# A change to a kernel

A Trainium2 kernel in Tile for eight cores. Each change is traced through the code before it is run; then its result is given, and at the end why.

## The inputs

From the reference program:

~~~python
D_MODEL = 2048
BATCH = 1
SEQ = 512
DEPTH = 1
HEAD_DIM = 64
A_HEADS = 8
A_WIDTH = A_HEADS * HEAD_DIM
DILATED_PAIRS = ((128, 1), (512, 4), (2048, 16))
B_WIDTH = 512
CONV_WIDTH = 31
C_Q_HEADS = 16
C_KV_HEADS = 2
C_WIDTH = C_Q_HEADS * HEAD_DIM
C_WINDOW = 128
MIX_WIDTH = A_WIDTH + B_WIDTH + C_WIDTH
IN_WIDTHS = (A_WIDTH, A_WIDTH, A_WIDTH,
             B_WIDTH, B_WIDTH,
             C_WIDTH, C_KV_HEADS * HEAD_DIM, C_KV_HEADS * HEAD_DIM)
IN_WIDTH = sum(IN_WIDTHS)
D_FF = -(-(8 * D_MODEL) // (3 * 256)) * 256
BLOCK = 128
EPS = 1e-6
kernel_name = "hybrid_dilated_conformer_swa_sink_block"
_drawn_inputs = setup_float32
def setup_float32(seed: int = 0) -> dict:
    key = jax.random.key(0)
    ks = jax.random.split(key, 17)
    f32 = jnp.float32
    nrm = lambda k, shp: jax.random.normal(k, shp, dtype=f32)
    return {
        "x": nrm(ks[0], (BATCH, SEQ, D_MODEL)),
        "norm1_g": 1.0 + 0.02 * nrm(ks[1], (DEPTH, D_MODEL)),
        "w_in": nrm(ks[2], (DEPTH, D_MODEL, IN_WIDTH)) * D_MODEL ** -0.5,
        "a_q_g": 1.0 + 0.02 * nrm(ks[3], (DEPTH, HEAD_DIM)),
        "a_k_g": 1.0 + 0.02 * nrm(ks[4], (DEPTH, HEAD_DIM)),
        "conv_w": nrm(ks[5], (DEPTH, CONV_WIDTH, B_WIDTH)) * CONV_WIDTH ** -0.5,
        "conv_b": 0.02 * nrm(ks[6], (DEPTH, B_WIDTH)),
        "conv_ln_g": 1.0 + 0.02 * nrm(ks[7], (DEPTH, B_WIDTH)),
        "conv_ln_b": 0.02 * nrm(ks[8], (DEPTH, B_WIDTH)),
        "c_q_g": 1.0 + 0.02 * nrm(ks[9], (DEPTH, HEAD_DIM)),
        "c_k_g": 1.0 + 0.02 * nrm(ks[10], (DEPTH, HEAD_DIM)),
        "c_sinks": 0.5 * nrm(ks[11], (DEPTH, C_Q_HEADS)),
        "w_out": nrm(ks[12], (DEPTH, MIX_WIDTH, D_MODEL)) * MIX_WIDTH ** -0.5,
        "norm2_g": 1.0 + 0.02 * nrm(ks[13], (DEPTH, D_MODEL)),
        "w_gate": nrm(ks[14], (DEPTH, D_MODEL, D_FF)) * D_MODEL ** -0.5,
        "w_up": nrm(ks[15], (DEPTH, D_MODEL, D_FF)) * D_MODEL ** -0.5,
        "w_down": nrm(ks[16], (DEPTH, D_FF, D_MODEL)) * D_FF ** -0.5,
    }
def setup_float32(seed=0):
    import zlib
    import numpy as np
    out = dict(_drawn_inputs(seed))
    spreads = {}
    factors = {'norm1_g': 6.191,
     'a_q_g': 8.0,
     'a_k_g': 8.0,
     'conv_b': 17.287,
     'conv_ln_g': 35.366,
     'conv_ln_b': 36.42,
     'c_q_g': 8.0,
     'c_k_g': 8.0,
     'c_sinks': 200.0,
     'norm2_g': 12.438}
    for name, (base, spread) in spreads.items():
        noise = np.random.default_rng([zlib.crc32(name.encode()), seed]).standard_normal(out[name].shape)
        drawn = base * np.exp(spread * noise) if base else spread * noise
        out[name] = __import__('jax').numpy.asarray(drawn.astype(out[name].dtype))
    for name, factor in factors.items():
        out[name] = (out[name] * factor).astype(out[name].dtype)
    return out
def setup_inputs():
    return {k: jnp.asarray(v).astype(jnp.bfloat16) for k, v in setup_float32(0).items()}
~~~

## The kernel

This version passes the check below.

~~~python
import contextlib
import numpy as np
import ml_dtypes
import concourse.bass as bass
from concourse import mybir
BF = mybir.dt.bfloat16
F32 = mybir.dt.float32
FR = mybir.dt.float32r
A = mybir.AluOpType
AF = mybir.ActivationFunctionType
AX = mybir.AxisListType
EPS = 1e-6
NEG = -1e30
GROUP = [list(range(8))]
ALL = ("core_a", "core_b", "hbm")
def input_shard_spec():
    return {
        "conv_w": (None, None, ALL),
        "conv_b": (None, ALL),
        "conv_ln_g": (None, ALL),
        "conv_ln_b": (None, ALL),
        "c_sinks": (None, ALL),
        "w_out": (None, None, ALL),
        "norm2_g": (None, ALL),
        "w_gate": (None, None, ALL),
        "w_up": (None, None, ALL),
        "w_down": (None, None, ALL),
    }
def _tables():
    i = np.arange(128)[:, None]
    j = np.arange(128)[None, :]
    ident = (i == j).astype(np.float32)
    ident2 = (i % 64 == np.arange(64)[None, :]).astype(np.float32)
    blk = (i // 64 == j // 64).astype(np.float32) / 64.0
    def mult(dist):
        m = ((dist >= 0) & (dist <= 128)).astype(np.float32)
        m += ((dist >= 0) & (dist % 4 == 0))
        m += ((dist >= 0) & (dist % 16 == 0))
        return m
    mC = [np.where((128 * d + i - j >= 0) & (128 * d + i - j <= 127), 0.0, NEG) for d in (1, 0)]
    ms = [mult(128 * d + i - j) for d in (3, 2, 1, 0)]
    ln = [np.where(m > 0, np.log(np.maximum(m, 1)), NEG).astype(np.float32) for m in ms]
    hi = [m.astype(ml_dtypes.bfloat16).astype(np.float32) for m in ln]
    lo = [np.where(m > 0, a - b, 0.0) for m, a, b in zip(ms, ln, hi)]
    t1 = np.concatenate([ident, ident2, blk], 1)
    t2 = np.concatenate(mC + hi + lo, 1)
    return t1.astype(ml_dtypes.bfloat16), t2.astype(ml_dtypes.bfloat16)
def kernel(tc, ins, outs):
    nc = tc.nc
    V, S, G, T = nc.vector, nc.scalar, nc.gpsimd, nc.tensor
    out = outs[0]
    t1np, t2np = _tables()
    t1d = nc.inline_tensor(t1np, name="tab1")
    t2d = nc.inline_tensor(t2np, name="tab2")
    dep_info = mybir.DependencyInfo(mybir.DependencyClass.Sync, mybir.DependencyReason.DATA)
    def after(a, b):
        tc.add_manual_dep(a.ins, b.ins.name, dep_info)
    cst = tc.sbuf_pool(name="cst", bufs=1)
    main = tc.sbuf_pool(name="main", bufs=1)
    wk = tc.sbuf_pool(name="wk", bufs=2)
    stack = contextlib.ExitStack()
    psp = tc.psum_pool(name="psp", bufs=8)
    order = tc.manual_schedule(engines={mybir.EngineType.Activation, mybir.EngineType.PE, mybir.EngineType.DVE})
    with cst as cp, main as mp, wk as wp, psp as pp, order:
        def bank():
            return pp.tile([128, 512], F32, name="bank", tag="bank")
        def bankb():
            return pp.tile([128, 1024], BF, name="bankb", tag="bank")
        t1 = cp.tile([128, 320], BF, name="t1")
        ident, ident2, blk = t1[:, 0:128], t1[:, 128:192], t1[:, 192:320]
        identr = cp.tile([128, 128], FR, name="identr")
        ones = cp.tile([128, 128], BF, name="ones")
        onesf = cp.tile([128, 128], F32, name="onesf")
        g1 = cp.tile([128, 16], F32, name="g1")
        vec = cp.tile([128, 8], F32, name="vec")
        ckg = cp.tile([128, 64], BF, name="ckg")
        sink = cp.tile([128, 2], BF, name="sink")
        qs = cp.tile([128, 2], F32, name="qs")
        skf = cp.tile([128, 2], F32, name="skf")
        nsk = cp.tile([128, 2], F32, name="nsk")
        wo = mp.tile([128, 2, 8, 256], BF, name="wo")
        wgu = mp.tile([128, 16, 1408], BF, name="wgu")
        xs = mp.tile([128, 4, 256], BF, name="xs")
        mixAB = [mp.tile([128, 256], BF, name=f"mixAB{h}") for h in range(2)]
        mixC = [mp.tile([128, 256], BF, name=f"mixC{h}") for h in range(2)]
        gAB = [mp.tile([128, 8, 256], BF, name=f"gAB{h}") for h in range(2)]
        gC = [mp.tile([128, 8, 256], BF, name=f"gC{h}") for h in range(2)]
        x1 = mp.tile([128, 2, 512], BF, name="x1")
        x1g = [mp.tile([128, 2, 256], BF, name=f"x1g{h}") for h in range(2)]
        gX = [mp.tile([128, 8, 512], BF, name=f"gX{h}") for h in range(2)]
        st1 = [mp.tile([1, 512], F32, name=f"st1{h}") for h in range(2)]
        gst1 = [mp.tile([8, 512], F32, name=f"gst1{h}") for h in range(2)]
        st2 = [mp.tile([1, 256], F32, name=f"st2{h}") for h in range(2)]
        gst2 = [mp.tile([8, 256], F32, name=f"gst2{h}") for h in range(2)]
        RB = [mp.tile([128, 256], F32, name=f"RB{h}") for h in range(2)]
        gA = [[mp.tile([128, 8, 256], BF, name=f"gA0{i}") for i in range(5)], []]
        gL = [mp.tile([128, 4, 256], BF, name="gL0"), None]
        cur = [None, 0]
        def bcast(dst, src, pattern="R p f -> S p R f", sizes=None):
            cc = cur[0]
            s = cc.sems[cur[1]]
            cur[1] += 1
            inc = cc.remote_dma_broadcast_einops(dst, src, remote_sem=s, repeat=pattern, sizes=sizes)
            cc.wait_inc(s, inc, acquire=[dst])
        def sigmoid(dst, src, tmp):
            V.tensor_scalar(tmp, src, -43.0, None, A.max)
            S.activation(tmp, tmp, AF.Exp, scale=-1.0)
            S.activation(tmp, tmp, AF.Ln, bias=1.0)
            S.activation(dst, tmp, AF.Exp, scale=-1.0)
        def fill(g, n):
            r = None
            for _ in range(n):
                r = next(g, None)
            return r
        def drain(g):
            r = None
            for v in g:
                r = v
            return r
        hooks = {}
        def gate_up(hf):
            gx = gX[hf][:].rearrange("p r (m c) -> p (r m) c", m=2)
            def finish(i, pg):
                pgv = pg[:].rearrange("p (t c) -> p t c", t=2)
                np_ = 128 if i < 5 else 64
                gu = wp.tile([128, 2, 256], BF, name="gu")
                if i < 5:
                    V.tensor_tensor(gu[:], pgv, RB[hf][:].unsqueeze(1).to_broadcast([128, 2, 256]), A.mult)
                else:
                    V.tensor_tensor(gu[0:64, 0, :], pg[0:64, 0:256], RB[hf][0:64, :], A.mult)
                    V.tensor_tensor(gu[0:64, 1, :], pg[64:128, 0:256], RB[hf][64:128, :], A.mult)
                sg = wp.tile([128, 256], F32, name="sg", tag="sg")
                sgv = sg[0:np_, :]
                sigmoid(sgv, gu[0:np_, 0, :], sgv)
                yield
                yield
                yield
                yield
                yield
                at = wp.tile([128, 256], BF, name="at")
                V.tensor_tensor(gu[0:np_, 0, :], gu[0:np_, 0, :], gu[0:np_, 1, :], A.mult)
                done = V.tensor_tensor(at[0:np_, :], gu[0:np_, 0, :], sgv, A.mult)
                if i < 5:
                    bcast(gA[hf][i][:], at[:])
                else:
                    bcast(gL[hf][:], at[0:64, :], "R (q a) f -> S (R q) a f", {"a": 4})
                for f in hooks.get((hf, i), ()):
                    after(f, done)
            fin = iter(())
            for i in range(6):
                pg = bank()
                n = 0
                for t in range(2 if i < 5 else 1):
                    c0 = t * 768 + i * 128 if i < 5 else 640
                    for k in range(16):
                        T.matmul(pg[:, t * 256:(t + 1) * 256], wgu[:, k, c0:c0 + 128], gx[:, k, :], start=k == 0, stop=k == 15)
                        n += 1
                        if n % 2 == 0:
                            next(fin, None)
                        yield
                drain(fin)
                fin = finish(i, pg)
            drain(fin)
            yield
        coll = tc.collective(
            replica_groups=GROUP,
            shared_outs=[t[:] for t in gAB + gC + gst1 + gX + gst2 + gA[0] + [gL[0]]],
            sems=18,
        )
        with tc.sbuf_pool(name="early", bufs=1) as ep, coll as cc:
            cur[:] = [cc, 0]
            hT = ep.tile([128, 16, 512], BF, name="hT")
            w = ep.tile([128, 16, 576], BF, name="w")
            t2 = ep.tile([128, 1280], BF, name="t2")
            mskC, mskH, mskL = t2[:, 0:256], t2[:, 256:768], t2[:, 768:1280]
            g1s = ep.tile([16, 128], BF, name="g1s")
            stg = ep.tile([32, 128], BF, name="stg")
            cw = ep.tile([32, 64], BF, name="cw")
            w2 = ep.tile([128, 16], F32, name="w2")
            Wd = ep.tile([128, 16, 64], BF, name="Wd")
            hp = ep.tile([128, 544], BF, name="hp")
            ss = ep.tile([128, 4], F32, name="ss")
            ssp = ep.tile([128, 4], F32, name="ssp")
            msx = ep.tile([128, 4], F32, name="msx")
            e2x = ep.tile([128, 4], F32, name="e2x")
            rs = ep.tile([128, 4], F32, name="rs")
            kss = ep.tile([128, 4], F32, name="kss")
            dgE = ep.tile([128, 4, 128], BF, name="dgE")
            qA = ep.tile([64, 512], FR, name="qA")
            kA = ep.tile([64, 512], FR, name="kA")
            qC = ep.tile([64, 2, 512], FR, name="qC")
            kC = ep.tile([64, 512], FR, name="kC")
            vA = ep.tile([128, 4, 64], BF, name="vA")
            vC = ep.tile([128, 4, 64], BF, name="vC")
            ckn = ep.tile([128, 4, 64], FR, name="ckn")
            xh = [t[:].rearrange("p (r k) c -> p r (k c)", r=2) for t in gX]
            def x(rb, c0, c1):
                return xh[rb // 2][:, rb % 2, c0:c1]
            S.dma_start(out=t1[:], in_=t1d[:, :])
            S.dma_start(out=g1s[:], in_=ins["norm1_g"][0].rearrange("(k p) -> k p", p=128))
            G.memset(stg[:], 0.0)
            G.memset(cw[:], 0.0)
            V.memset(ones[:], 1.0)
            V.memset(onesf[:], 1.0)
            V.memset(hp[:], 0.0)
            pid = nc.sync.partition_id()
            kv = nc.sync.snap(pid // 4)
            xv = ins["x"][0]
            xr = xv.rearrange("(r p) c -> p r c", p=128)
            wi = ins["w_in"][0].rearrange("(k p) c -> p k c", p=128)
            def load_w(c0, off, n, k0=0, k1=16):
                nc.sync.dma_start(out=w[:, k0:k1, c0:c0 + n], in_=wi[:, k0:k1, bass.ds(off, n)])
            def load_x(c0, c1):
                for h in range(2):
                    nc.sync.dma_start(out=xh[h][:, :, c0:c1], in_=xr[:, h * 2:h * 2 + 2, c0:c1])
            load_x(0, 512)
            load_x(512, 1024)
            load_w(0, 1536 + pid * 64, 64, 0, 8)
            load_w(64, 2048 + pid * 64, 64, 0, 8)
            load_x(1024, 1536)
            load_x(1536, 2048)
            load_w(0, 1536 + pid * 64, 64, 8, 16)
            load_w(64, 2048 + pid * 64, 64, 8, 16)
            G.dma_start(out=cw[0:31, :], in_=ins["conv_w"][0])
            G.dma_start(out=sink[:], in_=ins["c_sinks"][0:1, :].to_broadcast([128, 2]))
            G.dma_start(out=stg[0:2, :], in_=ins["norm2_g"][0].rearrange("(k p) -> k p", p=128))
            def small(q, row, c0, nm):
                q.dma_start(out=stg[row:row + 1, c0:c0 + 64], in_=ins[nm][0:1, :])
            small(G, 4, 0, "conv_b")
            small(G, 5, 0, "conv_ln_g")
            small(G, 6, 0, "conv_ln_b")
            load_w(128, 2560 + pid * 128, 128, 0, 8)
            load_w(128, 2560 + pid * 128, 128, 8, 16)
            small(nc.sync, 3, 0, "c_q_g")
            small(nc.sync, 3, 64, "c_q_g")
            small(nc.sync, 2, 0, "a_q_g")
            small(nc.sync, 2, 64, "a_k_g")
            nc.sync.dma_start(out=ckg[:], in_=ins["c_k_g"][0:1, :].to_broadcast([128, 64]))
            load_w(256, 1024 + pid * 64, 64)
            load_w(320, 3712 + kv * 64, 64)
            load_w(384, 3584 + kv * 64, 64)
            load_w(448, pid * 64, 64)
            load_w(512, 512 + pid * 64, 64)
            nc.sync.dma_start(out=t2[:], in_=t2d[:, :])
            wov = ins["w_out"][0]
            nc.sync.dma_start(out=wo[:, 1, :, :], in_=wov[1024:2048, :].rearrange("(r p) c -> p r c", p=128))
            nc.sync.dma_start(out=xs[:], in_=xr[:, :, bass.ds(pid * 256, 256)])
            nc.sync.dma_start(out=wo[0:64, 0, :, :], in_=wov[0:512, :].rearrange("(r p) c -> p r c", p=64))
            nc.sync.dma_start(out=wo[64:128, 0, :, :], in_=wov[512:1024, :].rearrange("(r p) c -> p r c", p=64))
            wgv = ins["w_gate"][0].rearrange("(k p) c -> p k c", p=128)
            wuv = ins["w_up"][0].rearrange("(k p) c -> p k c", p=128)
            gu2 = []
            for kc in range(2):
                k8 = slice(kc * 8, kc * 8 + 8)
                nc.sync.dma_start(out=wgu[:, k8, 0:256], in_=wgv[:, k8, 0:256])
                gu2.append(nc.sync.dma_start(out=wgu[:, k8, 768:1024], in_=wuv[:, k8, 0:256]))
            gu2 = []
            for kc in range(4):
                k4 = slice(kc * 4, kc * 4 + 4)
                gu2.append(nc.sync.dma_start(out=wgu[:, k4, 256:704], in_=wgv[:, k4, 256:704]))
                gu2.append(nc.sync.dma_start(out=wgu[:, k4, 1024:1408], in_=wuv[:, k4, 256:640]))
            gu2.append(nc.sync.dma_start(out=wgu[:, :, 704:768], in_=wuv[:, :, 640:704]))
            def paced(inst, n=1):
                for _ in range(n):
                    if gu2:
                        after(gu2.pop(0), inst)
            S.preload_act_table_set("natural_log_exp_and_others")
            pv = bankb()
            T.transpose(pv[:, 0:16], g1s[:, :], ident[0:16, 0:16])
            V.tensor_copy(g1[:], pv[:, 0:16])
            ug = bank()
            for c in range(4):
                for j in range(2):
                    pb = bankb()
                    for i in range(2):
                        k = c * 4 + j * 2 + i
                        for rb in range(4):
                            T.transpose(pb[:, i * 512 + rb * 128:i * 512 + (rb + 1) * 128], x(rb, k * 128, (k + 1) * 128), ident)
                    for i in range(2):
                        k = c * 4 + j * 2 + i
                        if i == 0:
                            V.tensor_scalar(hT[:, k, :], pb[:, 0:512], g1[:, k:k + 1], None, A.mult)
                        else:
                            S.activation(hT[:, k, :], pb[:, 512:1024], AF.Copy, scale=g1[:, k:k + 1])
                if c < 3:
                    V.scalar_tensor_tensor(x(3, c * 512, c * 512 + 512), x(3, c * 512, c * 512 + 512), 1.0, x(3, c * 512, c * 512 + 512), A.mult, A.mult,
                                           accum_out=ssp[:, c:c + 1])
                if c == 1:
                    for k in range(8):
                        T.matmul(ug[:], w[:, k, 0:128], hT[:, k, :], start=k == 0, stop=False)
            S.activation(x(0, 0, 2048), x(0, 0, 2048), AF.Square, accum_out=ss[:, 0:1])
            V.scalar_tensor_tensor(x(1, 0, 2048), x(1, 0, 2048), 1.0, x(1, 0, 2048), A.mult, A.mult, accum_out=ss[:, 1:2])
            def row_stats(h):
                c = slice(h * 2, h * 2 + 2)
                V.tensor_scalar(msx[:, c], ss[:, c], 1.0 / 2048, EPS, A.mult, A.add)
                S.activation(rs[:, c], msx[:, c], AF.Ln)
                S.activation(rs[:, c], rs[:, c], AF.Exp, scale=-0.5)
                V.tensor_scalar(e2x[:, c], msx[:, c], EPS, None, A.mult)
                V.tensor_tensor(dgE[:, c, :], ident.unsqueeze(1).to_broadcast([128, 2, 128]), e2x[:, c].unsqueeze(2).to_broadcast([128, 2, 128]), A.mult)
            row_stats(0)
            for k in range(8, 16):
                T.matmul(ug[:], w[:, k, 0:128], hT[:, k, :], start=False, stop=k == 15)
            def proj(c0, n0, n1):
                ps = bank()
                for k in range(16):
                    yield T.matmul(ps[:, 0:n1 - n0], w[:, k, c0:c0 + 128], hT[:, k, n0:n1], start=k == 0, stop=k == 15)
                yield ps
            def vck(h2):
                pr = bank()
                prv = pr[:, 0:384].rearrange("p (b c) -> p b c", b=2)
                for b in range(2):
                    rb = h2 * 2 + b
                    for k in range(16):
                        yield T.matmul(prv[:, b, :], hT[:, k, rb * 128:(rb + 1) * 128], w[:, k, 256:448], start=k == 0, stop=k == 15)
                yield prv
            def conv(h):
                yp = bank()
                for i in range(16):
                    yield T.matmul(yp[0:64, 0:256], Wd[:, i, :], hp[:, h * 256 + 2 * i:h * 256 + 2 * i + 256], start=i == 0, stop=i == 15)
                yield yp
            pc = proj(128, 0, 512)
            fill(pc, 8)
            tp_ = bankb()
            T.transpose(tp_[0:64, 32:64], cw[:, :], ident[0:32, 0:32])
            T.transpose(tp_[:, 0:32], stg[:, :], ident[0:32, 0:32])
            V.tensor_scalar(w2[0:64, :], tp_[0:64, 32:64:2], 1.0, None, A.mult)
            V.tensor_scalar(w2[64:128, :], tp_[0:64, 33:64:2], 1.0, None, A.mult)
            G.tensor_tensor(Wd[:], ident2.unsqueeze(1).to_broadcast([128, 16, 64]),
                            w2[:].unsqueeze(2).to_broadcast([128, 16, 64]), A.mult)
            V.tensor_copy(vec[:], tp_[:, 0:8])
            wb = {}
            def gate_a(h):
                c = slice(h * 256, h * 256 + 256)
                dgR = wa.tile([128, 2, 128], F32, name="dgR", tag="f1k", bufs=4)
                V.tensor_tensor(dgR[:], ident.unsqueeze(1).to_broadcast([128, 2, 128]), rs[:, h * 2:h * 2 + 2].unsqueeze(2).to_broadcast([128, 2, 128]), A.mult)
                rsb = bank()
                T.matmul(rsb[:, 0:256], onesf[:], dgR[:].rearrange("p a b -> p (a b)"), start=True, stop=True)
                RSB = wa.tile([128, 256], F32, name="RSB", tag="f1k", bufs=4)
                S.copy(RSB[:], rsb[:, 0:256])
                ugs = wa.tile([128, 256], F32, name="ugs", tag="f1k", bufs=4)
                V.tensor_tensor(ugs[:], ug[:, c], RSB[:], A.mult)
                th = wa.tile([64, 256], F32, name="th", tag="t64")
                sigmoid(th[:], ugs[64:128, :], th[:])
                wb[h] = ugs, th
            def gate_b(h):
                ugs, th = wb.pop(h)
                V.tensor_tensor(hp[0:64, 30 + h * 256:30 + h * 256 + 256], th[:], ugs[0:64, :], A.mult)
                a, b = (0, 286) if h == 0 else (285, 543)
                V.tensor_copy(hp[64:128, a:b], hp[0:64, a + 1:b + 1])
            wa = stack.enter_context(tc.sbuf_pool(name="wa", bufs=2, reuse_waits="tile"))
            gate_a(0)
            S.activation(x(2, 0, 2048), x(2, 0, 2048), AF.Square, accum_out=ss[:, 2:3])
            V.scalar_tensor_tensor(x(3, 1536, 2048), x(3, 1536, 2048), 1.0, x(3, 1536, 2048), A.mult, A.mult, accum_out=ssp[:, 3:4])
            V.tensor_reduce(ss[:, 3:4], ssp[:], AX.X, A.add)
            fill(pc, 8)
            psC = fill(pc, 1)
            V.tensor_scalar(qs[:], vec[:, 2:4], 0.125, None, A.mult)
            V.tensor_copy(identr[:], ident)
            V.tensor_copy(skf[:], sink[:])
            V.tensor_scalar(nsk[:], sink[:], -1.0, None, A.mult)
            gate_b(0)
            def sq_of(ps, c):
                sq = wa.tile([128, 256], BF, name="sq")
                S.activation(sq[:], ps[:, c], AF.Square)
                return sq
            def norm_stat(sq, h):
                mp_ = bank()
                T.matmul(mp_[:, 0:256], ones[:], dgE[:, h * 2:h * 2 + 2, :].rearrange("p a b -> p (a b)"), start=True, stop=False)
                T.matmul(mp_[:, 0:256], blk, sq[:], start=False, stop=True)
                r = wa.tile([128, 256], F32, name="qr", tag="f1k", bufs=4)
                S.activation(r[:], mp_[:, 0:256], AF.Ln)
                S.activation(r[:], r[:], AF.Exp, scale=-0.5)
                return r
            def qC_norm(h, r):
                c = slice(h * 256, h * 256 + 256)
                for e in range(2):
                    hs = slice(e * 64, e * 64 + 64)
                    V.scalar_tensor_tensor(qC[:, e, c], psC[hs, c], qs[hs, 1:2], r[hs, :], A.mult, A.mult)
            def qkA_norm(h, ps, r):
                c = slice(h * 256, h * 256 + 256)
                V.scalar_tensor_tensor(qA[:, c], ps[0:64, 0:256], qs[0:64, 0:1], r[0:64, :], A.mult, A.mult)
                V.scalar_tensor_tensor(kA[:, c], ps[64:128, 0:256], vec[64:128, 2:3], r[64:128, :], A.mult, A.mult)
            def ck_norm(h2, prv):
                for b in range(2):
                    rb = h2 * 2 + b
                    ks = wa.tile([128, 64], BF, name="ks")
                    S.activation(ks[:], prv[:, b, 128:192], AF.Square, accum_out=kss[:, rb:rb + 1])
                kh = kss[:, h2 * 2:h2 * 2 + 2]
                V.scalar_tensor_tensor(kh, kh, 1.0 / 64, e2x[:, h2 * 2:h2 * 2 + 2], A.mult, A.add)
                S.activation(kh, kh, AF.Ln)
                S.activation(kh, kh, AF.Exp, scale=-0.5)
                for b in range(2):
                    rb = h2 * 2 + b
                    V.scalar_tensor_tensor(ckn[:, rb, :], prv[:, b, 128:192], kss[:, rb:rb + 1], ckg[:], A.mult, A.mult)
            def ck_T(h2):
                kp = bank()
                for b in range(2):
                    T.matmul(kp[0:64, b * 128:(b + 1) * 128], ckn[:, h2 * 2 + b, :], identr[:], start=True, stop=True)
                S.copy(kC[:, h2 * 256:h2 * 256 + 256], kp[0:64, 0:256])
            def v_copy(h2, prv):
                for b in range(2):
                    rb = h2 * 2 + b
                    V.tensor_scalar(vC[:, rb, :], prv[:, b, 64:128], rs[:, rb:rb + 1], None, A.mult)
                    V.tensor_scalar(vA[:, rb, :], prv[:, b, 0:64], rs[:, rb:rb + 1], None, A.mult)
            ys = {}
            def conv_stat(h, yp):
                y = wa.tile([64, 256], BF, name="y")
                ysq = wa.tile([64, 256], BF, name="ysq", bufs=1)
                V.tensor_scalar(y[:], yp[0:64, 0:256], vec[0:64, 4:5], None, A.add)
                V.tensor_tensor(ysq[:], y[:], y[:], A.mult)
                ys[h] = y, ysq
            def conv_send(h):
                sp = bank()
                for j, t in enumerate(ys[h]):
                    T.matmul(sp[0:1, j * 256:(j + 1) * 256], ones[0:64, 0:1], t[:], start=True, stop=True)
                S.copy(st1[h][:], sp[0:1, :])
                bcast(gst1[h][:], st1[h][:], "R p f -> S (R p) f")
            ln = {}
            def ln_a(h):
                mu = bank()
                T.matmul(mu[0:64, :], onesf[0:8, 0:64], gst1[h][:], start=True, stop=True)
                mus = wa.tile([64, 256], F32, name="mus", tag="t64")
                var = wa.tile([64, 256], F32, name="var", tag="t64")
                V.tensor_scalar(mus[:], mu[0:64, 0:256], 1.0 / 512, None, A.mult)
                V.tensor_tensor(var[:], mus[:], mus[:], A.mult)
                V.scalar_tensor_tensor(var[:], mu[0:64, 256:512], 1.0 / 512, var[:], A.mult, A.subtract)
                V.tensor_scalar(var[:], var[:], 0.0, EPS, A.max, A.add)
                S.activation(var[:], var[:], AF.Ln)
                S.activation(var[:], var[:], AF.Exp, scale=-0.5)
                ln[h] = mus, var
            def ln_b(h):
                mus, var = ln[h]
                V.tensor_tensor(mus[:], ys[h][0][:], mus[:], A.subtract)
                V.tensor_tensor(mus[:], mus[:], var[:], A.mult)
                V.tensor_scalar(mus[:], mus[:], vec[0:64, 5:6], vec[0:64, 6:7], A.mult, A.add)
                sigmoid(var[:], mus[:], var[:])
            def ln_c(h):
                mus, var = ln[h]
                V.tensor_tensor(mixAB[h][64:128, :], mus[:], var[:], A.mult)
                bcast(gAB[h][64:128, :, :], mixAB[h][64:128, :])
            class Unit:
                def __init__(self, qb, dil):
                    self.qb, self.dil = qb, dil
                    self.H = 1 if dil else 2
                    self.k0 = 0 if dil else max(qb - 1, 0)
                    self.nk = (qb + 1 - self.k0) * 128
                def scores(self):
                    qb, nk, k0 = self.qb, self.nk, self.k0
                    self.sp = sp = bank()
                    if self.dil:
                        T.matmul(sp[:, 0:nk], ident, mskH[:, 512 - nk:512], start=True, stop=False)
                        T.matmul(sp[:, 0:nk], ident, mskL[:, 512 - nk:512], start=False, stop=False)
                        T.matmul(sp[:, 0:nk], qA[:, qb * 128:(qb + 1) * 128], kA[:, 0:nk], start=False, stop=True)
                        return
                    for h in range(2):
                        T.matmul(sp[:, h * nk:(h + 1) * nk], ident, mskC[:, 256 - nk:256], start=h == 0, stop=False, skip_group_check=True)
                    for h in range(2):
                        T.matmul(sp[:, h * nk:(h + 1) * nk], qC[:, h, qb * 128:(qb + 1) * 128], kC[:, k0 * 128:k0 * 128 + nk],
                                 start=False, stop=h == 1, skip_group_check=True)
                def exps(self):
                    H, nk, tag = self.H, self.nk, "CA"[self.dil]
                    spv = self.sp[:, 0:H * nk].rearrange("p (h c) -> p h c", h=H)
                    negM = wa.tile([128, H], F32, name="negM" + tag)
                    V.tensor_reduce(negM[:], spv, AX.X, A.max, negate=True)
                    if not self.dil:
                        V.tensor_tensor(negM[:], negM[:], nsk[:], A.min)
                        self.es = es = wa.tile([128, H], F32, name="es")
                        V.tensor_tensor(es[:], negM[:], skf[:], A.add)
                    self.P = wa.tile([128, H, 512 // H], BF, name="P" + tag, tag="P", bufs=3)
                    self.den = wa.tile([128, H], F32, name="den" + tag)
                    for h in range(H):
                        S.activation(self.P[:, h, 0:nk], spv[:, h, :], AF.Exp, bias=negM[:, h:h + 1], accum_out=self.den[:, h:h + 1])
                    if not self.dil:
                        S.activation(es[:], es[:], AF.Exp)
                def diag(self):
                    H, den = self.H, self.den
                    if not self.dil:
                        V.tensor_tensor(den[:], den[:], self.es[:], A.add)
                    V.reciprocal(den[:], den[:])
                    self.dg = wa.tile([128, H, 128], BF, name="dg" + "CA"[self.dil])
                    for h in range(H):
                        V.tensor_scalar(self.dg[:, h, :], ident, den[:, h:h + 1], None, A.mult)
                def turn(self):
                    H, nkb = self.H, self.nk // 128
                    tp = bank()
                    for kb in range(nkb):
                        for h in range(H):
                            o = (kb * H + h) * 128
                            T.matmul(tp[:, o:o + 128], self.P[:, h, kb * 128:(kb + 1) * 128], self.dg[:, h, :], start=True, stop=True)
                    self.pT = wa.tile([128, 512], BF, name="pT" + "CA"[self.dil], tag="pT", bufs=3)
                    n = nkb * H * 128
                    if self.dil:
                        paced(V.tensor_copy(self.pT[:, 0:n], tp[:, 0:n]))
                    else:
                        paced(S.copy(self.pT[:, 0:n], tp[:, 0:n]))
                def values(self, op):
                    n, H, nkb = self.H * 128, self.H, self.nk // 128
                    c = (self.qb % 2) * n
                    vv = vA if self.dil else vC
                    for kb in range(nkb):
                        T.matmul(op[0:64, c:c + n], vv[:, self.k0 + kb, :], self.pT[:, kb * n:kb * n + n], start=kb == 0, stop=kb == nkb - 1)
            def outC(hf, op):
                opv = op[0:64, :].rearrange("p (b h c) -> p h b c", b=2, h=2)
                for h in range(2):
                    V.tensor_copy(mixC[hf][h * 64:h * 64 + 64, :].rearrange("p (b c) -> p b c", b=2), opv[:, h])
                bcast(gC[hf][:], mixC[hf][:])
            def outA(hf, op):
                V.tensor_copy(mixAB[hf][0:64, :], op[0:64, 0:256])
                bcast(gAB[hf][0:64, :, :], mixAB[hf][0:64, :])
            po = {}
            def o_windowed(hf):
                p = po[hf] = bank()
                for m in range(2):
                    pm = p[:, m * 256:(m + 1) * 256]
                    for b in range(2):
                        T.matmul(pm[:, b * 128:(b + 1) * 128], xs[:, hf * 2 + b, m * 128:(m + 1) * 128], ident, start=m + b == 0, stop=False, skip_group_check=True)
                for m in range(2):
                    pm = p[:, m * 256:(m + 1) * 256]
                    for k in range(8):
                        yield T.matmul(pm, wo[:, 1, k, m * 128:(m + 1) * 128], gC[hf][:, k, :], start=False, stop=False, skip_group_check=True)
            def o_rest(hf):
                for m in range(2):
                    pm = po[hf][:, m * 256:(m + 1) * 256]
                    for k in range(8):
                        yield T.matmul(pm, wo[:, 0, k, m * 128:(m + 1) * 128], gAB[hf][:, k, :], start=False, stop=m == 1 and k == 7, skip_group_check=True)
            def x1_send(hf):
                pv_ = po[hf][:].rearrange("p (m c) -> p m c", m=2)
                i_ = V.tensor_tensor(x1g[hf][:], pv_, vec[:, 0:2].unsqueeze(2).to_broadcast([128, 2, 256]), A.mult)
                bcast(gX[hf][:], x1g[hf][:].rearrange("p m r -> p (m r)"))
                sq1 = wp.tile([128, 512], BF, name="sq1", bufs=1)
                S.activation(sq1[:], po[hf][:], AF.Square)
                S.copy(x1[:, :, hf * 256:hf * 256 + 256], pv_)
                return sq1
            def x1_stat(hf, sq1):
                sps = bank()
                for m in range(2):
                    T.matmul(sps[0:1, 0:256], ones[:, 0:1], sq1[:, m * 256:(m + 1) * 256], start=m == 0, stop=m == 1)
                V.tensor_copy(st2[hf][:], sps[0:1, 0:256])
                bcast(gst2[hf][:], st2[hf][:], "R p f -> S (R p) f")
            def rb_tile(hf):
                rs2 = bank()
                T.matmul(rs2[:, 0:256], onesf[0:8, :], gst2[hf][:], start=True, stop=True)
                rt = wp.tile([128, 256], F32, name="rt", tag="sg")
                V.tensor_scalar(rt[:], rs2[:, 0:256], 1.0 / 2048, EPS, A.mult, A.add)
                S.activation(rt[:], rt[:], AF.Ln)
                S.activation(RB[hf][:], rt[:], AF.Exp, scale=-0.5)
            c0_ = slice(0, 256)
            c1_ = slice(256, 512)
            cv0, cv1 = conv(0), conv(1)
            v0, v1 = vck(0), vck(1)
            a0, a1 = proj(448, 0, 256), proj(448, 256, 512)
            sqc = sq_of(psC, c0_)
            fill(v0, 16)
            r = norm_stat(sqc, 0)
            yp = fill(cv0, 17)
            prv = fill(v0, 17)
            conv_stat(0, yp)
            qC_norm(0, r)
            ck_norm(0, prv)
            conv_send(0)
            psA = fill(a0, 17)
            sqa = sq_of(psA, c0_)
            row_stats(1)
            ck_T(0)
            C = [Unit(qb, False) for qb in range(4)]
            D = [Unit(qb, True) for qb in range(4)]
            C[0].scores()
            C[1].scores()
            C[0].exps()
            r = norm_stat(sqa, 0)
            v_copy(0, prv)
            C[1].exps()
            qkA_norm(0, psA, r)
            fill(v1, 8)
            C[0].diag()
            C[0].turn()
            fill(v1, 8)
            D[0].scores()
            D[1].scores()
            C[1].diag()
            C[1].turn()
            op = bank()
            C[0].values(op)
            D[0].exps()
            D[1].exps()
            fill(v1, 8)
            C[1].values(op)
            outC(0, op)
            D[0].diag()
            D[0].turn()
            prv1 = fill(v1, 9)
            ln_a(0)
            D[1].diag()
            D[1].turn()
            op = bank()
            D[0].values(op)
            fill(a1, 8)
            D[1].values(op)
            outA(0, op)
            ln_b(0)
            psA1 = fill(a1, 9)
            ck_norm(1, prv1)
            sqc = sq_of(psC, c1_)
            sqa = sq_of(psA1, c0_)
            ln_c(0)
            r = norm_stat(sqc, 1)
            qC_norm(1, r)
            gate_a(1)
            ck_T(1)
            v_copy(1, prv1)
            oc0 = o_windowed(0)
            fill(oc0, 8)
            r = norm_stat(sqa, 1)
            gate_b(1)
            qkA_norm(1, psA1, r)
            fill(oc0, 8)
            yp = fill(cv1, 17)
            conv_stat(1, yp)
            drain(o_rest(0))
            sq1 = x1_send(0)
            conv_send(1)
            C[2].scores()
            C[3].scores()
            x1_stat(0, sq1)
            C[2].exps()
            C[3].exps()
            D[2].scores()
            C[2].diag()
            C[2].turn()
            D[2].exps()
            op = bank()
            C[2].values(op)
            C[3].diag()
            C[3].turn()
            C[3].values(op)
            outC(1, op)
            D[3].scores()
            gl = gate_up(0)
            fill(gl, 10)
            rb_tile(0)
            D[3].exps()
            D[2].diag()
            D[2].turn()
            fill(gl, 8)
            op = bank()
            D[2].values(op)
            D[3].diag()
            fill(gl, 4)
            D[3].turn()
            ln_a(1)
            fill(gl, 8)
            D[3].values(op)
            outA(1, op)
            ln_b(1)
            fill(gl, 20)
            ln_c(1)
            oc1 = o_windowed(1)
            fill(gl, 10)
            drain(oc1)
            fill(gl, 24)
            drain(o_rest(1))
            sq1 = x1_send(1)
            fill(gl, 10)
            x1_stat(1, sq1)
            fill(gl, 30)
            rb_tile(1)
            drain(gl)
            stack.close()
        with tc.sbuf_pool(name="late", bufs=1, reuse_waits="tile") as lp:
            gA[1] = [lp.tile([128, 8, 256], BF, name=f"gA1{i}") for i in range(5)]
            gL[1] = lp.tile([128, 4, 256], BF, name="gL1")
            gO = [lp.tile([128, 8, 256], BF, name=f"gO{i}") for i in range(4)]
            wd = lp.tile([128, 8, 5, 256], BF, name="wd")
            wdl = lp.tile([128, 4, 256], BF, name="wdl")
            wdv = ins["w_down"][0].rearrange("(r f) c -> r f c", r=8)
            for r in range(8):
                i_ = r // 2
                hooks.setdefault((1, i_), []).extend([
                    nc.sync.dma_start(out=wd[:, r, :, :], in_=wdv[r, 0:640, :].rearrange("(i p) c -> p i c", p=128)),
                    nc.sync.dma_start(out=wdl[r * 16:r * 16 + 16, :, :], in_=wdv[r, 640:704, :].rearrange("(p a) c -> p a c", a=4))])
            hooks.clear()
            coll2 = tc.collective(
                replica_groups=GROUP,
                shared_outs=[t[:] for t in gA[1] + [gL[1]] + gO],
                sems=10,
            )
            with coll2 as cc:
                cur[:] = [cc, 0]
                drain(gate_up(1))
                for rb in range(4):
                    hf, r0 = rb // 2, (rb % 2) * 128
                    pd = bank()
                    n = 0
                    for i in range(5):
                        for r_ in range(8):
                            T.matmul(pd[:, 0:256], gA[hf][i][:, r_, r0:r0 + 128], wd[:, r_, i, :], start=n == 0, stop=False)
                            n += 1
                    for m in range(2):
                        T.matmul(pd[:, m * 128:(m + 1) * 128], x1[:, m, rb * 128:(rb + 1) * 128], ident, start=False, stop=False)
                    for a in range(4):
                        T.matmul(pd[:, 0:256], gL[hf][:, a, r0:r0 + 128], wdl[:, a, :], start=False, stop=a == 3)
                    ob = wp.tile([128, 256], BF, name="ob")
                    V.tensor_copy(ob[:], pd[:, 0:256])
                    bcast(gO[rb][:], ob[:])
                    nc.sync.dma_start(out=out[0, rb * 128:(rb + 1) * 128, :].rearrange("p (r c) -> p r c", r=8), in_=gO[rb][:])
~~~

## The check

Each version is built for the chip and then run in the instruction-level simulator with its race detector on. The run must end, and the outputs must be finite and agree with the reference within bounds. A version can fail by a data race, a semaphore race, a deadlock, NaN or inf, wrong values, a read of memory that it has not written, or a refusal by the build. The simulator fills memory that was never written with NaN and refuses most reads of bytes that still belong to an earlier tile. Tile gives a tile its slot at its first write; tiles of one tag take their slots in the order in which the code first writes them, while other ready work may be reordered; a deadlock over slots is found when the kernel is built.

## Change 1, to the kernel above

~~~diff
--- before.py
+++ after.py
@@ -60,8 +60,7 @@
     wk = tc.sbuf_pool(name="wk", bufs=2)
     stack = contextlib.ExitStack()
     psp = tc.psum_pool(name="psp", bufs=8)
-    order = tc.manual_schedule(engines={mybir.EngineType.Activation, mybir.EngineType.PE, mybir.EngineType.DVE})
-    with cst as cp, main as mp, wk as wp, psp as pp, order:
+    with cst as cp, main as mp, wk as wp, psp as pp:
         def bank():
             return pp.tile([128, 512], F32, name="bank", tag="bank")
         def bankb():
@@ -193,9 +192,9 @@
             vA = ep.tile([128, 4, 64], BF, name="vA")
             vC = ep.tile([128, 4, 64], BF, name="vC")
             ckn = ep.tile([128, 4, 64], FR, name="ckn")
-            xh = [t[:].rearrange("p (r k) c -> p r (k c)", r=2) for t in gX]
+            xh = wgu[:].rearrange("p k c -> p (k c)")[:, 0:8192].rearrange("p (r c) -> p r c", r=4)
             def x(rb, c0, c1):
-                return xh[rb // 2][:, rb % 2, c0:c1]
+                return xh[:, rb, c0:c1]
             S.dma_start(out=t1[:], in_=t1d[:, :])
             S.dma_start(out=g1s[:], in_=ins["norm1_g"][0].rearrange("(k p) -> k p", p=128))
             G.memset(stg[:], 0.0)
@@ -211,9 +210,9 @@
             def load_w(c0, off, n, k0=0, k1=16):
                 nc.sync.dma_start(out=w[:, k0:k1, c0:c0 + n], in_=wi[:, k0:k1, bass.ds(off, n)])
             def load_x(c0, c1):
-                for h in range(2):
-                    nc.sync.dma_start(out=xh[h][:, :, c0:c1], in_=xr[:, h * 2:h * 2 + 2, c0:c1])
-            load_x(0, 512)
+                nc.sync.dma_start(out=xh[:, :, c0:c1], in_=xr[:, :, c0:c1])
+            load_x(0, 256)
+            load_x(256, 512)
             load_x(512, 1024)
             load_w(0, 1536 + pid * 64, 64, 0, 8)
             load_w(64, 2048 + pid * 64, 64, 0, 8)
@@ -247,23 +246,6 @@
             nc.sync.dma_start(out=xs[:], in_=xr[:, :, bass.ds(pid * 256, 256)])
             nc.sync.dma_start(out=wo[0:64, 0, :, :], in_=wov[0:512, :].rearrange("(r p) c -> p r c", p=64))
             nc.sync.dma_start(out=wo[64:128, 0, :, :], in_=wov[512:1024, :].rearrange("(r p) c -> p r c", p=64))
-            wgv = ins["w_gate"][0].rearrange("(k p) c -> p k c", p=128)
-            wuv = ins["w_up"][0].rearrange("(k p) c -> p k c", p=128)
-            gu2 = []
-            for kc in range(2):
-                k8 = slice(kc * 8, kc * 8 + 8)
-                nc.sync.dma_start(out=wgu[:, k8, 0:256], in_=wgv[:, k8, 0:256])
-                gu2.append(nc.sync.dma_start(out=wgu[:, k8, 768:1024], in_=wuv[:, k8, 0:256]))
-            gu2 = []
-            for kc in range(4):
-                k4 = slice(kc * 4, kc * 4 + 4)
-                gu2.append(nc.sync.dma_start(out=wgu[:, k4, 256:704], in_=wgv[:, k4, 256:704]))
-                gu2.append(nc.sync.dma_start(out=wgu[:, k4, 1024:1408], in_=wuv[:, k4, 256:640]))
-            gu2.append(nc.sync.dma_start(out=wgu[:, :, 704:768], in_=wuv[:, :, 640:704]))
-            def paced(inst, n=1):
-                for _ in range(n):
-                    if gu2:
-                        after(gu2.pop(0), inst)
             S.preload_act_table_set("natural_log_exp_and_others")
             pv = bankb()
             T.transpose(pv[:, 0:16], g1s[:, :], ident[0:16, 0:16])
@@ -352,6 +334,23 @@
             S.activation(x(2, 0, 2048), x(2, 0, 2048), AF.Square, accum_out=ss[:, 2:3])
             V.scalar_tensor_tensor(x(3, 1536, 2048), x(3, 1536, 2048), 1.0, x(3, 1536, 2048), A.mult, A.mult, accum_out=ssp[:, 3:4])
             V.tensor_reduce(ss[:, 3:4], ssp[:], AX.X, A.add)
+            wgv = ins["w_gate"][0].rearrange("(k p) c -> p k c", p=128)
+            wuv = ins["w_up"][0].rearrange("(k p) c -> p k c", p=128)
+            gu2 = []
+            for kc in (1, 0):
+                k8 = slice(kc * 8, kc * 8 + 8)
+                nc.sync.dma_start(out=wgu[:, k8, 0:256], in_=wgv[:, k8, 0:256])
+                gu2.append(nc.sync.dma_start(out=wgu[:, k8, 768:1024], in_=wuv[:, k8, 0:256]))
+            gu2 = []
+            for kc in (3, 2, 1, 0):
+                k4 = slice(kc * 4, kc * 4 + 4)
+                gu2.append(nc.sync.dma_start(out=wgu[:, k4, 256:704], in_=wgv[:, k4, 256:704]))
+                gu2.append(nc.sync.dma_start(out=wgu[:, k4, 1024:1408], in_=wuv[:, k4, 256:640]))
+            gu2.append(nc.sync.dma_start(out=wgu[:, :, 704:768], in_=wuv[:, :, 640:704]))
+            def paced(inst, n=1):
+                for _ in range(n):
+                    if gu2:
+                        after(gu2.pop(0), inst)
             fill(pc, 8)
             psC = fill(pc, 1)
             V.tensor_scalar(qs[:], vec[:, 2:4], 0.125, None, A.mult)
~~~

### Trace

1. The diff, in order.
 - `order = tc.manual_schedule(...)` leaves the `with` line, so Activation, PE and DVE are no longer pinned to code order.
 - `xh` becomes one view of `wgu` instead of two views of `gX`, and `x()` indexes it as `xh[:, rb, c0:c1]`.
 - `load_x` becomes one DMA over four row blocks, and its first call is split into 0:256 and 256:512.
 - The `w_gate`/`w_up` loads and `paced` move from before the act-table preload to after `V.tensor_reduce(ss[:, 3:4], ...)`. The chunk orders become (1, 0) and (3, 2, 1, 0).
 - No tile, pool tag or semaphore count is added.

2. Shape of the new view. `wgu` is [128, 16, 1408], so a partition row holds 22528 bf16. The view takes elements 0:8192 and splits them as r=4 by 2048. x(0,0,128) is elements 0..127, x(1,512,640) is 2560..2687, and x(3,1920,2048) is 8064..8191. All lie inside the row, and partitions stay in dim 0. The end, 8192 = 5·1408 + 1152, puts x over k = 0..4 plus columns 0..1151 of k = 5. DMA source `xr[:, :, c0:c1]` is [128,4,256] on the first trip, matching the destination. The calls cover 0:256, 256:512, 512:1024, 1024:1536 and 1536:2048, so every x byte is written before a transpose reads it.

3. Do the weight loads overwrite x while it is still read? First trip, kc=1: `wgu[:, 8:16, 0:256]` starts at element 11264, clear of x. Second trip, kc=0: rows 0..7 overlap x. In code order the x accesses are the 64 transposes, the in-place squares of x(3) chunks 0..2, `S.activation(x(0...))`, the V square of x(1), `S.activation(x(2...))`, and the V square of x(3,1536,2048). All precede the moved block. Had the block stayed in its old place, the loads would have come before these reads; after the move each overlapping DMA is a recorded later write on the same tile `wgu`, so Tile gives it waits on those readers and writers. In the second loop kc=3 (rows 12..15) and kc=2 (8..11) are clear, while kc=1 (4..7) and kc=0 (0..3) overlap and get the same waits. The last load, `wgu[:, :, 704:768]`, overlaps in rows 0..5 and is likewise ordered. No unordered pair appears.

4. Are the matmul columns still complete? Gate columns 0:256 and 256:704 fill 0..703; up 640:704 fills 704..767; up 0:256 and 256:640 fill 768..1407. For i=4, t=1 the read is 1280..1407. For i=5 it is 640..767. All 16 k rows are covered by both kc loops whatever their order, so every byte read holds weights.

5. Can `paced` close a cycle with the moved loads? `gu2` holds 4·2 + 1 = 9 DMAs after the rebind. `turn` runs for C0, C1, D0, D1, C2, C3, D2, D3, so eight get a dependence and the ninth has none. Each waits for a `pT` copy. The copies depend on scores, which need `t2`, `w`, `hT` and statistics; all those loads stand ahead of the paced DMAs in the sync code. The late weight loads and output DMAs come after. `gate_up(0)` needs paced columns only from i=2, that is after 64 matmuls; before `D[3].turn` only 10 + 8 + 4 = 22 have been issued. The block is also defined before the first call of `turn`. No cycle is formed: x readers do not wait for any of these DMAs.

6. Without the pinned order, can slots deadlock? PSUM tag "bank" has 8 slots and the check states that tiles of one tag are first written in code order. Take the earliest compute instruction not yet run. Its inputs come from earlier instructions, and no later tile of its tag may have taken a slot before it. Its slot is thus needed under the same conditions as in straight code order, which fits 8 banks. The same argument covers "f1k" with 4, "t64" with 2 (th, mus, var, th, mus, var), "P"/"pT" with 3 and "sg" with 2. The paced DMAs are the exception to code order, but they claim no rotating slot and step 5 bounds them.

7. Can free PE order break an accumulation? The Trainium skill's PSUM page says that a start clears the written bits of the whole bank in its quadrants. Sensitive places are `scores`, where only h=0 starts; `o_windowed`, where only m+b=0 starts; and `values`, where `start=kb == 0` serves two column ranges of one `op`. For C: C[0] has one kb, C[1] two. If C[1]'s start fell between two of C[0]'s matmuls, a sum could be lost; with one kb there is no interior. For D[2] and D[3] sharing `op`, D[2] has three matmuls, and D[3]'s start inside them would matter. Tile tracks PSUM dependencies at bank level and gives two TensorE instructions on one bank queue order, so the pair stays in code order. `ug` and `pv`-like groups lie in different banks, where interleaving is harmless.

8. Do reordered engines read stale SBUF? `dgE`, `ss`, `rs`, `kss`, `ssp` are named operands, including `accum_out`, so RAW and WAR are tracked. `hp` is memset, then written by `gate_b`, then read by `conv`, also through named operands. The activations use Exp, Ln, Square and Copy; the preload names a set with exp and ln, and table placement follows the emitted order.

9. The collective side. Sends under `coll`: 2 st1, 4 gAB halves, 2 gC, 2 gX, 2 gst2, 5 gA0, 1 gL = 18, equal to `sems=18`. The second has 6 + 4 = 10. Each send has its own semaphore and `acquire=[dst]`. `gX` is now touched only by the broadcast, [128,8,512] from [128,512], fully written before `gate_up` reads it; the earlier local use under a shared buffer is gone. How the waits are placed on queues is not in the printed lines.

10. Weighing. The riskiest new access is the kc=0 weight load over x in `wgu`; its code position after the last x access closes it. The residual doubt is free scheduling around shared banks and remote waits, where bank-level tracking and code-order slots answer the visible cases. No certain fault remains; the forecast is that the version passes.

Verdict before the run: it passes the check (chance of passing: 80 in 100).

### Result

The version passed the check.

## Why change 1 passed

A near version deadlocked:

~~~text
concourse.bass_interp.DeadlockException: Deadlock detected!
Core 0, ins I-223, InstDMACopy from kernel.py::259 deadlocked waiting for instruction I-567, InstTensorCopy from kernel.py::494 to complete in instruction I-223
Core 0, ins I-224, InstDMACopy from kernel.py::260 deadlocked waiting for instruction I-595, InstTensorCopy from kernel.py::494 to complete in instruction I-224
Core 0, ins I-225, InstDMACopy from kernel.py::259 deadlocked waiting for instruction I-628, InstTensorCopy from kernel.py::492 to complete in instruction I-225
[cut]
~~~

From that version to this one:

~~~diff
--- before.py
+++ after.py
@@ -247,21 +247,4 @@
             nc.sync.dma_start(out=wo[0:64, 0, :, :], in_=wov[0:512, :].rearrange("(r p) c -> p r c", p=64))
             nc.sync.dma_start(out=wo[64:128, 0, :, :], in_=wov[512:1024, :].rearrange("(r p) c -> p r c", p=64))
-            wgv = ins["w_gate"][0].rearrange("(k p) c -> p k c", p=128)
-            wuv = ins["w_up"][0].rearrange("(k p) c -> p k c", p=128)
-            gu2 = []
-            for kc in (1, 0):
-                k8 = slice(kc * 8, kc * 8 + 8)
-                nc.sync.dma_start(out=wgu[:, k8, 0:256], in_=wgv[:, k8, 0:256])
-                gu2.append(nc.sync.dma_start(out=wgu[:, k8, 768:1024], in_=wuv[:, k8, 0:256]))
-            gu2 = []
-            for kc in (3, 2, 1, 0):
-                k4 = slice(kc * 4, kc * 4 + 4)
-                gu2.append(nc.sync.dma_start(out=wgu[:, k4, 256:704], in_=wgv[:, k4, 256:704]))
-                gu2.append(nc.sync.dma_start(out=wgu[:, k4, 1024:1408], in_=wuv[:, k4, 256:640]))
-            gu2.append(nc.sync.dma_start(out=wgu[:, :, 704:768], in_=wuv[:, :, 640:704]))
-            def paced(inst, n=1):
-                for _ in range(n):
-                    if gu2:
-                        after(gu2.pop(0), inst)
             S.preload_act_table_set("natural_log_exp_and_others")
             pv = bankb()
@@ -352,4 +335,21 @@
             V.scalar_tensor_tensor(x(3, 1536, 2048), x(3, 1536, 2048), 1.0, x(3, 1536, 2048), A.mult, A.mult, accum_out=ssp[:, 3:4])
             V.tensor_reduce(ss[:, 3:4], ssp[:], AX.X, A.add)
+            wgv = ins["w_gate"][0].rearrange("(k p) c -> p k c", p=128)
+            wuv = ins["w_up"][0].rearrange("(k p) c -> p k c", p=128)
+            gu2 = []
+            for kc in (1, 0):
+                k8 = slice(kc * 8, kc * 8 + 8)
+                nc.sync.dma_start(out=wgu[:, k8, 0:256], in_=wgv[:, k8, 0:256])
+                gu2.append(nc.sync.dma_start(out=wgu[:, k8, 768:1024], in_=wuv[:, k8, 0:256]))
+            gu2 = []
+            for kc in (3, 2, 1, 0):
+                k4 = slice(kc * 4, kc * 4 + 4)
+                gu2.append(nc.sync.dma_start(out=wgu[:, k4, 256:704], in_=wgv[:, k4, 256:704]))
+                gu2.append(nc.sync.dma_start(out=wgu[:, k4, 1024:1408], in_=wuv[:, k4, 256:640]))
+            gu2.append(nc.sync.dma_start(out=wgu[:, :, 704:768], in_=wuv[:, :, 640:704]))
+            def paced(inst, n=1):
+                for _ in range(n):
+                    if gu2:
+                        after(gu2.pop(0), inst)
             fill(pc, 8)
             psC = fill(pc, 1)
~~~

The place most open to failure is the overlay of `x` on `wgu`: the `w_gate`/`w_up` loads write bytes from which `x` is still read. The dependence Tile draws follows the order in which the code traces accesses. In the passing version the loads stand after the last `x` access, `V.scalar_tensor_tensor(x(3, 1536, 2048), ...)`, so each overlapping load waits for those readers, and no reader waits for a load.

The near version traced the same loads before `pv = bankb()`, ahead of every transpose and square of `x`. Those accesses then became readers of weight bytes and had to wait for the loads. Eight of the nine loads left in `gu2`, one for each call of `turn`, are held by `paced` behind the `pT` copies, and those copies descend from `hT` and `e2x`, which come from `x`. That closes a ring: paced load, `pT` copy, scores, `hT`, transpose of `x`, paced load.

The message shows one side: three `InstDMACopy` waiting for `InstTensorCopy` I-567, I-595 and I-628. By the order of `gu2` they are the kc=3 pair and the first kc=2 load, which do not overlap `x` and only hang on the ring. The other side, transposes waiting for the kc=1 and kc=0 loads, is not in the printed lines; it follows from the code, and the move of these loads is all that the diff between the two versions changes. In the kernel before the change the loads stood in that early place harmlessly, because `x` lived in `gX`. The rule comes from the code and from Tile's access tracking, and the message fits it.

On a chip. No chip run of this version is shown, and a pass in the simulator leaves that open.

The trace in hindsight. Step 3 decided it, with step 5's "x readers do not wait for any of these DMAs". Step 3 saw that the old place would put the loads before the reads, but did not follow that to the ring.

Step 7 is right that "D[2] has three matmuls, and D[3]'s start inside them would matter": nk = 384 gives three, and a start among them would make the next one overwrite the sum. Its "so the pair stays in code order" holds too. Between two TensorE instructions on one bank of one tile Tile gives only queue order, and that is the order in which the code traces them, also with `order` gone. The step's list of sensitive places leaves out `vck` and `gate_up`, which each start two groups in one bank.

Step 9's counts recount to 18 and 10.

Step 6 leaned on an argument about slots in code order, and step 9 left wait placement open; the build settles the first, and the pass settles the second for the simulator only.

To carry over. When a buffer is overlaid on a weight tile, check that the loads of the weights are traced after the last access of the overlay, above all where those loads are also made to wait by hand on results computed from the overlaid data.
